# A change to a kernel

A Trainium2 kernel in raw Bass. Each change is traced through the code before it is run; then its result is given, and at the end why.

## The inputs

From the reference program:

~~~python
D_MODEL = 1024
BATCH = 1
SEQ = 256
DEPTH = 1
N_META = 16
D_SSD = D_MODEL
D_CONF = D_MODEL
D_MIX = D_SSD + D_CONF
SSD_HEADDIM = 64
SSD_HEADS = D_SSD // SSD_HEADDIM
SSD_GROUPS = 4
SSD_HPG = SSD_HEADS // SSD_GROUPS
SSD_STATE = 128
SSD_CONV = 4
SSD_CHUNK = 128
D_XBC = D_SSD + 2 * SSD_GROUPS * SSD_STATE
CONF_KERNEL = 31
D_IN = D_SSD + D_XBC + SSD_HEADS + 2 * D_CONF
PEER_HEADS = 8
PEER_NKEYS = 128
PEER_EXPERTS = PEER_NKEYS * PEER_NKEYS
PEER_DKEY = 256
PEER_TOPK = 16
PEER_BLOCK = 256
EPS = 1e-5
DEPTH_2 = 2
CHUNK = 64
Q_BLOCK = 128
N_MIXERS = 3
NEG_INF = -1e30
REL_BUCKETS = 32
REL_MAX_DIST = 128
REL_HEADS = 16
D_FF = 2816
A_HEADS = 8
A_HD = 64
A_VD = 2 * A_HD
B_HEADS = 16
B_Q_RANK = 256
B_KV_RANK = 256
B_VD = 64
IDX_HEADS = 8
IDX_DIM = 64
TOPK_MAX = 256
C_Q_HEADS = 16
C_KV_HEADS = 2
C_GROUP = C_Q_HEADS // C_KV_HEADS
C_HD = 64
WINDOW = 128
WINDOW_CHUNKS = -(-WINDOW // CHUNK)
C_BEHIND = WINDOW_CHUNKS * CHUNK
_drawn_inputs = setup_inputs
def setup_inputs(seed=0):
    out = dict(first_inputs(seed))
    for name, value in second_inputs(seed + 1).items():
        if name != "x":
            out[name + "_2"] = value
    return out
def setup_inputs(seed=0):
    import zlib
    import numpy as np
    out = dict(_drawn_inputs(seed))
    spreads = {}
    factors = {'ssd_D': 2.938, 'conf_ln_b': 2.92, 'b_q_norm_2': 8.0}
    for name, (base, spread) in spreads.items():
        noise = np.random.default_rng([zlib.crc32(name.encode()), seed]).standard_normal(out[name].shape)
        drawn = base * np.exp(spread * noise) if base else spread * noise
        out[name] = __import__('jax').numpy.asarray(drawn.astype(out[name].dtype))
    for name, factor in factors.items():
        out[name] = (out[name] * factor).astype(out[name].dtype)
    return out
~~~

## The kernel

This version passes the check below. Parts that the changes do not touch are left out, as marked.

~~~python
from contextlib import ExitStack
import numpy as np
import concourse.bass as bass
from concourse import mybir
F32 = mybir.dt.float32
F32R = mybir.dt.float32r
BF16 = mybir.dt.bfloat16
U32 = mybir.dt.uint32
ALU = mybir.AluOpType
ACT = mybir.ActivationFunctionType
AX = mybir.AxisListType.X
P = 128
D = 1024
KD = D // P
SEQ = 256
META = 16
T = META + SEQ
RING = 4
FF_CHUNKS = 2816 // P
SLOT = KD * P
# ... lines 21 to 26 left out
HEADS = 16
GROUPS = 4
PEER_HEADS = 8
TOPK = 16
KEYS = 128
# ... lines 32 to 35 left out
REL = 528
UW = T + P
BUCKETS = 32
GATED_AT = HEADS * TILE_W + 4 * T + TILE_W + 3 * REL + HEADS * P + HEADS
# ... lines 40 to 51 left out
UNIT0, OUT0, UNITS, SPLIT0 = {}, {}, {}, {}
_u = _o = _v = 0
for _name, _units, _m, _outs, _nb in PHASES:
    UNIT0[_name], OUT0[_name], UNITS[_name], SPLIT0[_name] = _u, _o, _units, _v
# ... lines 56 to 66 left out
    _c += _n
N_VEC = _c
# ... lines 69 to 75 stand in the diff
def shape_constants():
    i = np.arange(P)
    con = np.zeros((P, N_CON), np.float32)
    put = lambda name, m: con.__setitem__((slice(None), slice(CON[name], CON[name] + m.shape[1])), m)
# ... lines 80 to 82 left out
    put("mean_256", np.full((P, P), 1 / 256))
    put("mean_64", (i[:, None] // 64 == i[None, :] // 64) / 64)
    put("mean_128", np.full((P, P), 1 / P))
    put("upper", i[:, None] <= i[None, :])
# ... lines 87 to 94 stand in the diff
    mask = np.concatenate(see, axis=1).astype(np.float32)
    rel = np.arange(REL) - (T - 1)
    n = np.abs(rel)
    half, exact = BUCKETS // 2, BUCKETS // 4
    large = exact + (np.log(np.maximum(n, 1).astype(np.float32) / np.float32(exact))
                     / np.float32(np.log(128 / exact)) * np.float32(half - exact)).astype(np.int32)
    bucket = np.where(rel > 0, half, 0) + np.where(n < exact, n, np.minimum(large, half - 1))
# ... lines 102 to 108 stand in the diff
        def sb(name, shape, dt=F32):
# ... lines 110 to 126 stand in the diff
        sq = sb("sq", [P, KD, T])
        rstd = sb("rstd", [P, T])
        std = sb("std", [P, T])
        with nc.sbuf_tensor("ring_lo", [P, RING, SLOT], F32R) as ring_lo:
# ... lines 131 to 136 left out
        top_i = sb("top_i", [P, 2, TOPK], U32)
        top_a = sb("top_a", [P, 2, TOPK], U32)
        ps = ctx.enter_context(nc.psum_tensor("ps", [P, 8, 512], F32))
        ident = con[:, CON["ident"]:CON["ident"] + P]
        def C(name, n=P):
            return con[:, CON[name]:CON[name] + n]
# ... lines 143 to 149 stand in the diff
        KEY_CHUNKS = [(0, P), (P, P), (2 * P, META)]
        class Carve:
            def __init__(self, base, size):
                self.base, self.at, self.size = base, 0, size
            def __call__(self, *shape):
                n = int(np.prod(shape))
                v = self.base[:, self.at:self.at + n]
                self.at += n
                assert self.at <= self.size, (self.at, self.size)
                if len(shape) == 2:
                    v = v.rearrange("p (a b) -> p a b", b=shape[1])
                elif len(shape) == 3:
                    v = v.rearrange("p (a b c) -> p a b c", b=shape[1], c=shape[2])
                return v
        def bc(v, axis, n):
            shape = list(v.shape)
            shape.insert(axis, n)
            return v.unsqueeze(axis).broadcast_to(shape)
        def at(v, i):
            if isinstance(i, int):
                return v[:, i]
            return v[:, bass.ds(i, 1)].rearrange("p a n -> p (a n)")
        vec_loaded, con_loaded, h_loaded = sem("vec_loaded"), sem("con_loaded"), sem("h_loaded")
        slot_loaded = [sem(f"slot_loaded_{i}") for i in range(RING)]
        unit_done = sem("unit_done")
        acc_free = sem("acc_free")
# ... lines 176 to 183 left out
            def link(ins):
                count[0] += 1
                ins.then_inc(step, 1)
                eng.wait_ge(step, count[0])
# ... lines 188 to 199 left out
        slot_t = sb("slot_t", [P, 3, SEQ])
        onehot = slot_t[0:BUCKETS, :, :].rearrange("p a t -> p (a t)")[:, 0:REL]
        rel_w = slot_t[0:BUCKETS, :, :].rearrange("p a t -> p (a t)")[:, REL:REL + HEADS]
        with nc.sbuf_tensor("mixer_part", [P, P * SEQ - REL - 2 * KD * HEADS], F32):
            with nc.sbuf_tensor("w_dt_hi", [P, KD, HEADS], F32R) as w_dt_hi:
                with nc.sbuf_tensor("w_dt_lo", [P, KD, HEADS], F32R) as w_dt_lo:
                    pass
        with nc.sbuf_tensor("before", [P, GATED_AT], F32):
            with nc.sbuf_tensor("gated_hi", [P, FF_CHUNKS, T], F32R) as gated_hi:
                with nc.sbuf_tensor("gated_lo", [P, FF_CHUNKS, T], F32R) as gated_lo:
                    with nc.sbuf_tensor("o_hi", [P, KD, T], F32R) as o_hi:
                        with nc.sbuf_tensor("o_lo", [P, KD, T], F32R) as o_lo:
                            with nc.sbuf_tensor("w_heads_hi", [P, KD, 8], F32R) as w_heads_hi:
                                with nc.sbuf_tensor("w_heads_lo", [P, KD, 8], F32R) as w_heads_lo:
                                    pass
        big = sb("big", [P, P * SEQ])
        m1 = Carve(big, P * SEQ)
# ... lines 217 to 220 left out
        xbc = m1(16, T)
# ... lines 222 to 224 left out
        conf = mix[:, KD:2 * KD, :]
# ... lines 226 to 231 left out
        b_tok = m1(2, GROUPS * P)
        conv_at = m1.at
        ecs, dec_l = m1(2, 512), m1(2, 512)
        gate_at = m1.at
# ... lines 236 to 241 stand in the diff
        m1.at = gate_at
        gate_std = m1(GROUPS, SEQ)
        m1.at = conv_at
        conv = m1(4, T)
# ... lines 246 to 251 left out
        hid = big[:, :].rearrange("p (i t) -> p i t", t=SEQ)
        m2 = Carve(big, P * SEQ)
        y_tok = m2(2, D)
        m2.at = P * SEQ - HEADS * (SEQ + KEYS + 2 * KEYS)
        q_t = m2(16, SEQ)
        keys_t = m2(16, KEYS)
# ... lines 258 to 273 stand in the diff
        mask = m3(1, TILE_W)
        top = m3.at
# ... lines 276 to 283 left out
        m3.at = GATED_AT + 2 * (FF_CHUNKS + KD) * T
# ... lines 285 to 292 left out
        m3.at = GATED_AT + 2 * (FF_CHUNKS + KD) * T + 2 * KD * 8 + 3 * D
# ... lines 294 to 296 left out
        m3.at = top
# ... lines 298 to 313 left out
        m3.at = turn_at
        pb_odd = m3(2, SOFT_W)
        assert m3.at <= turn_at + T + SEQ + 16 + 4 * SEQ
        m3.at = GATED_AT + 2 * (FF_CHUNKS + KD) * T + 2 * KD * 8
# ... lines 318 to 333 left out
        mean_mm, centred, csq_done, cstd_done, ln_in, mix_ready = [
            sem(n) for n in ("mean_mm", "centred", "csq_done", "cstd_done", "ln_in", "mix_ready")]
# ... lines 336 to 348 stand in the diff
            sem(n) for n in ("rel_loaded", "u_mm", "u_copied", "u_spread", "mask_loaded", "bias_loaded", "bias_ready")]
        silu_ready, gated_ready = sem("silu_ready"), sem("gated_ready")
# ... lines 351 to 365 left out
        b_logits, b_soft_in, b_exp, b_p_ready, b_turned, b_copied, b_o_mm = [
            sem(n) for n in ("b_logits", "b_soft_in", "b_exp", "b_p_ready", "b_turned", "b_copied", "b_o_mm")]
# ... lines 368 to 375 stand in the diff
        def part_high(eng, name, it, c):
            u = UNIT0[name] + c
            eng.wait_ge(slot_loaded[u % RING], (it + (u // RING + 1)) * 16)
            nc.scalar.activation(w_hi[:, u % RING, :], ring[:, u % RING, :], ACT.Copy).then_inc(hi_done, 1)
        def part_low(eng, name, it, c):
            u, v = UNIT0[name] + c, SPLIT0[name] + c
            eng.wait_ge(hi_done, it * 4 + (v + 1))
            eng.tensor_tensor(ring_lo[:, u % RING, :], ring[:, u % RING, :], w_hi[:, u % RING, :].bitcast(F32),
                              ALU.subtract).then_inc(split_done, 1)
# ... lines 385 to 390 left out
        def _(sp):
            def load_unit(name, i, s):
                w = a[name]
# ... lines 394 to 405 stand in the diff
            sp.dma_start(con[:, :], a["con"]).then_inc(con_loaded, 16)
            sp.dma_start(w_dt.rearrange("p k c -> p (k c)"), a["w_dt"]).then_inc(wdt_loaded, 16)
            for s in range(2):
                load_unit("xbc", s, s)
            sp.dma_start(onehot, a["onehot"]).then_inc(rel_loaded, 16)
            sp.dma_start(rel_w, a["rel"]).then_inc(rel_loaded, 16)
# ... lines 412 to 439 stand in the diff
            sp.wait_ge(u_spread, 16)
            skewed = bias_rows[:, P - 1:P - 1 + P * (REL - 1)].rearrange("h (q r) -> q h r", r=REL - 1)
            sp.dma_start(bias[:, :, 0:TILE_1], skewed[:, :, P:P + TILE_1]).then_inc(bias_loaded, 16)
            sp.dma_start(bias[:, :, TILE_1:TILE_W], skewed[:, :, 0:T]).then_inc(bias_loaded, 16)
# ... lines 444 to 447 left out
            for i, (part, n) in enumerate([(p, k) for p, n in (("b_lat", 4), ("b_idx", 1), ("b_uq", 9), ("b_uv", 2))
                                           for k in range(n)]):
                u = UNIT0["b_in"] + i
                sp.wait_ge(unit_done, u - RING + 1)
# ... lines 452 to 459 left out
        def _(pe):
# ... lines 461 to 482 left out
            def normed(c0, c1=T):
                return lambda k: hw_hi[:, k, c0:c1], lambda k: hw_lo[:, k, c0:c1]
# ... lines 485 to 494 left out
            def loop_8(name, parts, n, norm=None, c0=0, first=0, last=None):
                u0, o0 = SPLIT0[name], OUT0[name]
                if not first and not norm:
                    pe.wait_ge(acc_free, o0)
                if norm:
                    for s in range(RING):
                        pe.wait_ge(acc_free, o0 + s - 3)
                        if norm == "ffn1" and s == 0:
                            ffn1_first(u0, acc_bank(s, n), *parts)
                            continue
                        split(u0 + s + 1, s, acc_bank(s, n), *parts, normed_before=8 * NORM[norm] if s == 0 else None)
                        if s == 0:
                            summed_stats(norm, c0)
                with pe.Fori(1 if norm else first, last or UNITS[name] // RING) as it:
                    for s in range(RING):
                        pe.wait_ge(acc_free, it * 4 + (o0 + s - 3))
                        split(it * 4 + (u0 + s + 1), s, acc_bank(s, n), *parts)
# ... lines 512 to 557 left out
                    nc.tensor.matmul(ps[0:n, 4, a0:a0 + HEADS], C("upper")[0:n, 0:n], r, start=True, stop=True)
                    nc.tensor.matmul(ps[0:n, 4, a0 + HEADS:a0 + 2 * HEADS], C("later")[0:n, 0:n], r, start=True, stop=True)
                    last = nc.tensor.matmul(ps[:, 4, a0 + 2 * HEADS:a0 + 3 * HEADS], C("ones")[0:n, :], r, start=True, stop=True)
# ... lines 561 to 607 left out
            def mix_step(i):
# ... lines 609 to 611 left out
                for r in range(4):
                    hd = 4 * g + r
                    p0, c0 = (r % 2) * 64, (1 + r // 2) * P
                    dst = ps[p0:p0 + 64, (7, 3)[i % 2], c0:c0 + P]
# ... lines 616 to 702 left out
            for t in range(2):
                for b in range(4):
                    i = 4 * t + b
                    pe.wait_ge(acc_free, OUT0["query"] + (16 if t else 4 * b + 4))
                    if i >= 2:
                        pe.wait_ge(s_done, i - 1)
                    for j in range(4):
                        last = nc.tensor.matmul(ps[:, 5 + i % 2, j * P:(j + 1) * P], q_t[:, 4 * b + j, t * P:(t + 1) * P],
# ... lines 711 to 737 stand in the diff
                pe.wait_ge(hid_split, it * 4 + (s + 1))
# ... lines 739 to 745 stand in the diff
                last.then_inc(unit_done, 1)
            for s in range(RING):
                up_unit(0, s, s == 0, False)
            with pe.Fori(1, UNITS["up"] // RING - 1) as it:
                for s in range(RING):
                    up_unit(it, s, False, False)
            for s in range(RING):
                up_unit(UNITS["up"] // RING - 1, s, False, s == RING - 1)
            for j in range(KD):
# ... lines 755 to 761 stand in the diff
                n = 8 * NORM["ffn1"]
# ... lines 763 to 809 left out
            def spread_qk(i):
                hd, part = i // 2, i % 2
# ... lines 812 to 814 left out
                rows = pair_rows[:, row:row + 2, :].rearrange("p a n -> p (a n)")
# ... lines 816 to 887 left out
            nc.tensor.matmul(ps[:, 2, 0:2], C("ones")[0:64, :], small[0:64, 0, 0:2], start=True, stop=True).then_inc(lam_mm, 1)
# ... lines 889 to 1106 left out
        def _(dve):
# ... lines 1108 to 1122 left out
            def low(name, c, it=0):
                part_low(V_, name, it, c)
# ... lines 1125 to 1260 left out
            def keep_state(c):
                dve.wait_ge(state_mm, c + 1)
                for half in range(2):
                    dst = state[:, c, half * 512:(half + 1) * 512]
# ... lines 1265 to 1273 left out
            def decay_in(i):
                c, g = 1 + i // 4, i % 4
                dve.wait_ge(x_mm, i + 1)
                dst = dec_l[:, i % 2, :].rearrange("p (r l) -> p r l", l=P)
# ... lines 1278 to 1283 left out
            def decay_out(i):
                dve.wait_ge(dec_done, i + 1)
                dst = dec_l[:, i % 2, :].rearrange("p (r l) -> p r l", l=P)
# ... lines 1287 to 1343 left out
            for e in range(16):
                V_.tensor_tensor(q_t[:, e, :], result("query", e, SEQ), rstd[:, META:T], ALU.mult).then_inc(acc_free, 1)
                if e:
                    low("query", e + 2)
                if e < KD:
                    V_.scalar_tensor_tensor(sq[:, e, META:T], h[:, e, META:T], V("norm_ffn", e), rstd[:, META:T],
                                            ALU.mult, ALU.mult).then_inc(xn_raw, 1)
            dve.wait_ge(xn_raw, KD)
            for k in range(KD):
                link(V_.tensor_copy(hw_hi[:, k, META:T], sq[:, k, META:T]))
                V_.tensor_tensor(hw_lo[:, k, META:T], sq[:, k, META:T], hw_hi[:, k, META:T].bitcast(F32),
                                 ALU.subtract).then_inc(xn_ready, 1)
            def top16(values, places, src):
                for r in range(2):
                    v, ix = values[:, 8 * r:8 * r + 8], places[:, 8 * r:8 * r + 8]
                    step(V_.max(v, src))
# ... lines 1360 to 1463 stand in the diff
                V_.tensor_tensor(hid_parts[:, 2 + b, :], at(hid, it * 4 + c), hid_parts[:, b, :].bitcast(F32),
                                 ALU.subtract).then_inc(hid_split, 1)
# ... lines 1466 to 1480 left out
            link(V_.tensor_tensor(hw_lo[:, :, 0:META], scaled, hw_hi[:, :, 0:META].bitcast(F32), ALU.subtract))
            link(V_.tensor_tensor(meta_sq, h_meta, h_meta, ALU.mult))
            for s in range(UNITS["up"] - RING, UNITS["up"]):
# ... lines 1484 to 1496 stand in the diff
                V_.scalar_tensor_tensor(hw_lo[:, k, META:T], h[:, k, META:T], gain_1[:, k:k + 1], hw_hi[:, k, META:T].bitcast(F32),
                                        ALU.mult, ALU.subtract).then_inc(hw_ready, 1)
# ... lines 1499 to 1566 left out
            def norm_qk(i):
                hd, part = i // 2, i % 2
# ... lines 1569 to 1776 left out
        def _(act):
# ... lines 1778 to 1786 left out
            def high(name, c, it=0):
                part_high(act, name, it, c)
# ... lines 1789 to 1841 left out
            def tap_product(n):
                for at_step in range(made[0], min(made[0] + n, len(POOL_TILES) * POOL_STEPS)):
# ... lines 1844 to 1853 left out
                    for k in range(2 * p, min(2 * p + 2, CONF_TAPS)):
                        dst = (products[:, p % 2, :] if p else tap_sums)[:, (k % 2) * SEQ:(k % 2 + 1) * SEQ]
# ... lines 1856 to 1901 left out
            for k in range(KD):
                act.wait_ge(centred, k + 1)
                A_(hid_sq(k), conf[:, k, :], ACT.Square).then_inc(csq_done, 1)
            act.wait_ge(mean_mm, 2)
            A_(std[:, 0:SEQ], ps[:, 4, 0:SEQ], ACT.Sqrt, bias=eps[EPS_1]).then_inc(cstd_done, 1)
            for k in range(KD):
                act.wait_ge(ln_in, k + 1)
                A_(mix[:, KD + k, :], conf[:, k, :], ACT.Silu, bias=V("ln_b", k), scale=V("ln_g", k)).then_inc(mix_ready, 1)
            for k in range(KD):
                act.wait_ge(acc_free, OUT0["mix_out"] + k + 1)
                A_(sq[:, k, META:T], h[:, k, META:T], ACT.Square).then_inc(sq_ready, 1)
                if 5 <= k < 7:
                    high("query", k - 5)
            high("query", 2)
            root("peer", META, EPS_1)
# ... lines 1917 to 1958 stand in the diff
                for s in range(RING):
                    high("up", s + 2, it)
                    hidden_high(it, s + 2)
            A_(table_in, eps[EPS_2], ACT.Sqrt)
            for s in range(UNITS["up"] - RING, UNITS["up"]):
                high("up", s + 2)
                if s + 2 < UNITS["up"]:
# ... lines 1966 to 1972 stand in the diff
                A_(sq[:, k, META:T], h[:, k, META:T], ACT.Square).then_inc(sq_ready, 1)
            def ffn(f, c0):
                high(f"ffn{f}_in", 2)
                if f == 1:
                    act.wait_ge(stat_ready, NORM["ffn1"] + 1)
                    A_(std[:, 0:META], ps[:, 4, 0:META], ACT.Sqrt, bias=eps[EPS_2])
                    A_(std[:, META:T], ps[:, 4, META:T], ACT.Sqrt, bias=eps_both).then_inc(std_ready, 1)
                    A_(q_a[:, 0, 0:SEQ], ps[:, 5, 0:SEQ], ACT.Sqrt, bias=eps[EPS_1]).then_inc(h_ready, 1)
# ... lines 1981 to 2023 left out
            def a_exp(hd):
                act.wait_ge(soft_in, hd + 1)
                c = 16 + 12 * (hd % 2)
                for m in range(2):
                    s = soft[:, 2 * (hd % 2) + m, :]
                    for r, (a0, a1) in enumerate(((0, TILE_1), (TILE_1, TILE_W))):
                        i = c + 2 * m + r
                        ins = A_(s[:, a0:a1], s[:, a0:a1], ACT.Exp, bias=small[:, 0, i + 4:i + 5],
                                 accum_out=small[:, 0, i + 8:i + 9])
# ... lines 2033 to 2191 left out
            for j in range(KD):
                if j < 4:
                    high("b_out", j + 4)
                elif j < 6:
                    high("ffn4_in", j - 4)
                act.wait_ge(acc_free, OUT0["b_out"] + j + 1)
                A_(sq[:, j, META:T], h[:, j, META:T], ACT.Square).then_inc(sq_ready, 1)
# ... lines 2199 to 2204 stand in the diff
            nc.gpsimd.memset(group_mean, 0.0).then_inc(pads_clear, 1)
            pool.wait_ge(pads_clear, 3)
            nc.gpsimd.tensor_copy(group_mean[:, GROUPS - 1:GROUPS], C("mean_256", 1)).then_inc(pads_clear, 1)
            for e in range(UNITS["xbc"] + 10):
                part_low(nc.gpsimd, "xbc", 0, e)
            for c in range(2):
# ... lines 2211 to 2213 left out
                nc.gpsimd.tensor_tensor(xdtd[0:n, c, :].rearrange("p (h d) -> p h d", d=64),
                                        xdt[0:n, c, :].rearrange("p (h d) -> p h d", d=64),
                                        bc(cum[0:n, c, HEADS:2 * HEADS], 2, 64), ALU.mult).then_inc(xdtd_done, 1)
# ... lines 2217 to 2235 left out
            for i in range(8):
# ... lines 2237 to 2243 left out
                nc.gpsimd.tensor_tensor(cs_c[:, i % 2, :].rearrange("p (r l) -> p r l", l=P),
                                        ecs[:, i % 2, :].rearrange("p (r l) -> p r l", l=P),
                                        bc(xbc[:, 12 + g, t0:t0 + P], 1, 4), ALU.mult).then_inc(cs_done, 1)
                tap_add(2)
            tap_add(len(POOL_TILES) * POOL_STEPS - added[0])
            def sum_squares(norm, c0):
                at0 = (KD - 1) * SUMMED[norm]
                for k in range(1, KD):
                    pool.wait_ge(sq_ready, 8 * NORM[norm] + k + 1)
                    if k > 1:
# ... lines 2254 to 2267 stand in the diff
            nc.gpsimd.memset(head_mean[:, :], 0.0).then_inc(means_made, 1)
            pool.wait_ge(means_made, 1)
# ... lines 2270 to 2276 left out
            nc.gpsimd.tensor_copy(head_mean[:, KD - 1:KD], C("mean_128", 1)).then_inc(means_made, 1)
# ... lines 2278 to 2311 left out
def layout(i):
# ... lines 2313 to 2347 left out
    a["vec"] = np.concatenate([
# ... lines 2349 to 2352 left out
        np.tile(f["a_qk_norm_2"][0], (1, 2)).T, pad(f["a_lambda_2"][0].T), f["a_subln_2"][0][:, None],
# ... lines 2354 to 2368 left out
~~~

## The check

Each version is built for the chip and then run in the instruction-level simulator with its race detector on. The run must end, and the outputs must be finite and agree with the reference within bounds. A version can fail by a data race, a semaphore race, a deadlock, NaN or inf, wrong values, a read of memory that it has not written, or a refusal by the build. The simulator fills memory that was never written with NaN and refuses most reads of bytes that still belong to an earlier tile.

## Change 1, to the kernel above

~~~diff
--- before.py
+++ after.py
@@ -69,7 +69,7 @@
 CON = {}
 _c = 0
 for _name, _n in [("ident", P), ("mean_d", P), ("ones", P), ("mean_256", P), ("mean_64", P),
-                  ("mean_128", P), ("upper", P), ("later", P), ("causal", P), ("iota", P), ("iota_8", 16), ("eps", 2)]:
+                  ("mean_128", P), ("upper", P), ("later", P), ("causal", P), ("iota", P), ("eps", 2), ("place", 2), ("token", 2)]:
     CON[_name] = _c
     _c += _n
 N_CON = _c
@@ -87,8 +87,9 @@
     put("later", i[:, None] > i[None, :])
     put("causal", np.where(i[:, None] <= i[None, :], 0, NEG))
     put("iota", np.broadcast_to(i, (P, P)))
-    put("iota_8", np.broadcast_to(8 * np.arange(16), (P, 16)))
     put("eps", np.broadcast_to([EPS_1, EPS_2], (P, 2)))
+    put("place", np.broadcast_to([KEYS * SEQ, SEQ], (P, 2)))
+    put("token", np.stack([i, P + i], 1))
     chunk = np.concatenate([np.zeros(META), 1 + np.arange(SEQ) // 64])
     see = [np.where(chunk[None, :w] <= chunk[META + P * t:META + P * (t + 1), None], 0, NEG)
            for t, w in ((0, TILE_1), (1, T))]
@@ -102,7 +103,9 @@
     onehot = (np.arange(BUCKETS)[:, None] == bucket[None, :]).astype(np.float32)
     return con, mask, onehot
 def build(nc, a, out):
-    h_spill = nc.dram_tensor("h_spill", (P, KD, SEQ), F32, kind="Internal").ap()
+    gates = nc.dram_tensor("gates", (KEYS * KEYS * SEQ, 1), F32, kind="Internal").ap()
+    gate_pairs = gates.rearrange("(n e p t) o -> n p e (t o)", e=2, p=P, t=SEQ)
+    gate_units = gates.rearrange("(e p t) o -> e p (t o)", p=P, t=SEQ)
     bias_rows = nc.dram_tensor("bias_rows", (HEADS, P * REL), F32, kind="Internal").ap()
     u_table = nc.dram_tensor("u_table", (HEADS, REL), F32, kind="Internal").ap()
     with ExitStack() as ctx:
@@ -110,17 +113,10 @@
             return ctx.enter_context(nc.sbuf_tensor(name, shape, dt))
         def sem(name):
             return ctx.enter_context(nc.semaphore(name))
-        with nc.sbuf_tensor("router", [P, KD * T], F32) as router:
-            pass
-        with nc.sbuf_tensor("hot_keys_2", [P, 2, 8, P], F32) as hot_b:
-            pass
         h = sb("h", [P, KD, T])
-        with nc.sbuf_tensor("high_digit", [P, P, 16], F32) as high_digit:
-            with nc.sbuf_tensor("diff", [P, 2, 8, P], F32) as diff:
-                pass
         hw_hi = sb("hw_hi", [P, KD, T], F32R)
         hw_lo = sb("hw_lo", [P, KD, T], F32R)
-        with nc.sbuf_tensor("hots", [P, KD * T], F32) as hots:
+        with nc.sbuf_tensor("router", [P, KD * T], F32) as router:
             pass
         with nc.sbuf_tensor("hid_parts", [P, 4, SEQ], F32R) as hid_parts:
             pass
@@ -143,7 +139,7 @@
         def V(name, j=0, rows=P):
             return vec[0:rows, VEC[name] + j:VEC[name] + j + 1]
         eps = {EPS_1: con[:, CON["eps"]:CON["eps"] + 1], EPS_2: con[:, CON["eps"] + 1:CON["eps"] + 2]}
-        TURN_AT = 28
+        EXP_AT = [min(7 + 13 * g // 2 + 4, UNITS["down"] - 4) for g in range(2 * PEER_HEADS)]
         LOW_ROUNDS = (0, 1, 2, 4, 5)
         SOFT_W = 2 * P + 3 * P
         SOFT_TILES = ((0, TILE_1), (2 * P, 2 * P + T))
@@ -236,6 +232,7 @@
         cs_c = m1(2, 512)
         products = m1(2, 512)
         group_mean = m1(1, GROUPS - 1 + P)[:, 0, :]
+        blank = m1(1, SEQ)[:, 0, :]
         m1_end = m1.at
         m1.at = state_at
         state = m1(2, D)
@@ -258,16 +255,15 @@
         SAFE = m2.at // SEQ // RING
         scores = m2(2, HEADS, KEYS)
         rt = Carve(router, KD * T)
+        gate = rt(2, P)
+        slot = rt(2, P).bitcast(U32)
         top_v, top_f = rt(2, TOPK), rt(2, TOPK)
+        pos_f, place, top_0, gate_sum = rt(2, TOPK), rt(1, TOPK)[:, 0, :], rt(1, HEADS)[:, 0, :], rt(1, HEADS)[:, 0, :]
+        rt.at = RING * SEQ
+        gate_tile = rt(RING, SEQ)
+        rt.at = RING * SEQ
         cand = rt(TOPK, TOPK)
-        pick_a, pick_b = rt(TOPK, TOPK), rt(TOPK, TOPK)
-        pos_f = rt(2, TOPK)
-        exp_1, exp_2, gate = rt(2, P), rt(2, P), rt(2, P)
-        gsum = rt(2, PEER_HEADS)
-        ht = Carve(hots, KD * T)
-        hot_a = ht(2, 8, P)
-        zeros = ht(1, P)[:, 0, :]
-        exp_high, exp_low = rt(2, P), rt(2, P)
+        pick = rt(TOPK, 2, TOPK)
         m3 = Carve(big, P * SEQ)
         bias = m3(HEADS, TILE_W)
         up_a, up_b = m3(2, T), m3(2, T)
@@ -336,13 +332,13 @@
         conf_done, tap_products, tap_added = sem("conf_done"), sem("tap_products"), sem("tap_added")
         keys_loaded, s_mm, s_done, xn_ready = [
             sem(n) for n in ("keys_loaded", "s_mm", "s_done", "xn_ready")]
-        gate_in, gate_exp, route_turned = [
-            sem(n) for n in ("gate_in", "gate_exp", "route_turned")]
+        gate_in, gate_exp, gate_ready = [
+            sem(n) for n in ("gate_in", "gate_exp", "gate_ready")]
+        blank_made, blanked = sem("blank_made"), sem("blanked")
+        scattered = [sem(f"scattered_{t}") for t in range(2)]
+        gate_loaded = [sem(f"gate_loaded_{s}") for s in range(RING)]
         y_tok_ready, y_tok_half = sem("y_tok_ready"), sem("y_tok_half")
-        gates_mm, gated_hid, y_acc = sem("gates_mm"), sem("gated_hid"), sem("y_acc")
-        slots_ready = sem("slots_ready")
-        hot_dve, hot_act, hot_diff, hot_abs = [
-            sem(n) for n in ("hot_dve", "hot_act", "hot_diff", "hot_abs")]
+        gated_hid, y_acc = sem("gated_hid"), sem("y_acc")
         meta_loaded = sem("meta_loaded")
         u_saved = sem("u_saved")
         rel_loaded, u_mm, u_copied, u_spread, mask_loaded, bias_loaded, bias_ready = [
@@ -368,8 +364,8 @@
         part_mm, score_step = sem("part_mm"), sem("score_step")
         hi_done = sem("hi_done")
         split_done = sem("split_done")
-        hid_hi_done, hid_split, h_spilled, h_back, xn_raw, gated_raw, gated_hi_done, hwf_ready = [
-            sem(n) for n in ("hid_hi_done", "hid_split", "h_spilled", "h_back", "xn_raw", "gated_raw", "gated_hi_done", "hwf_ready")]
+        hid_hi_done, hid_split, xn_raw, gated_raw, gated_hi_done, hwf_ready = [
+            sem(n) for n in ("hid_hi_done", "hid_split", "xn_raw", "gated_raw", "gated_hi_done", "hwf_ready")]
         def hid_sq(k):
             return glu[:, k, 0:SEQ]
         block = ctx.enter_context(nc.Block())
@@ -394,12 +390,20 @@
                 m, c = w.shape[2], w.shape[3]
                 src = w[i] if isinstance(i, int) else w[bass.ds(i, 1)].rearrange("a p k c -> (a p) k c")
                 sp.dma_start(ring[:, s, 0:m * c], src.rearrange("p k c -> p (k c)")).then_inc(slot_loaded[s], 16)
-            def stream(name, first=0, last=None):
+            def clear_pair(n):
+                dst = gate_pairs[n] if isinstance(n, int) else gate_pairs[bass.ds(n, 1)].rearrange("a p e t -> (a p) e t")
+                sp.dma_start(dst, bc(blank, 1, 2)).then_inc(blanked, 16)
+            def stream(name, first=0, last=None, pair0=None):
                 u0, n = UNIT0[name], UNITS[name]
                 with sp.Fori(first, last or n // RING) as it:
                     for s in range(RING):
                         sp.wait_ge(unit_done, it * RING + (u0 + s - RING + 1))
                         load_unit(name, it * RING + s, s)
+                        if pair0 is not None:
+                            clear_pair(it * RING + (pair0 + s))
+            def load_gate(i, s):
+                src = gate_units[i] if isinstance(i, int) else gate_units[bass.ds(i, 1)].rearrange("a p t -> (a p) t")
+                sp.dma_start(gate_tile[:, s, :], src).then_inc(gate_loaded[s], 16)
             sp.dma_start(h[:, :, META:T], a["x"]).then_inc(h_loaded, 16)
             sp.dma_start(h[:, :, 0:META], a["meta"]).then_inc(h_loaded, 16)
             sp.dma_start(vec[:, :], a["vec"]).then_inc(vec_loaded, 16)
@@ -412,28 +416,34 @@
             for s in range(2, RING):
                 load_unit("xbc", s, s)
             sp.dma_start(w_heads[:, :, :].rearrange("p k c -> p (k c)"), a["w_heads"]).then_inc(rel_loaded, 16)
-            stream("xbc", 1)
-            for name in ("conf", "z"):
-                stream(name)
+            sp.wait_ge(blank_made, 1)
+            stream("xbc", 1, None, -RING)
+            stream("conf", 0, None, 12)
+            stream("z", 0, None, 28)
             for i in range(UNITS["mix_out"]):
                 half, j = i // KD, i % KD
                 u = UNIT0["mix_out"] + i
                 sp.wait_ge(unit_done, u - RING + 1)
                 load_unit("mix_out", 2 * j + half, u % RING)
-            stream("query", 0, 2)
+                clear_pair(36 + i)
+            stream("query", 0, 2, 52)
             sp.wait_ge(hw_ready, 8 * NORM["peer"] + 8)
             sp.dma_start(keys_t.rearrange("p k c -> p (k c)"), a["keys"]).then_inc(keys_loaded, 16)
-            stream("query", 2, 3)
-            sp.wait_ge(acc_free, OUT0["mix_out"] + KD)
-            sp.dma_start(h_spill, h[:, :, META:T]).then_inc(h_spilled, 16)
+            stream("query", 2, 3, 52)
             stream("query", 3)
             stream("down")
+            for t in range(2):
+                sp.wait_ge(scattered[t], 16 * PEER_HEADS * TOPK)
+            for s in range(RING):
+                load_gate(s, s)
             stream("up", 0, 1)
-            sp.wait_ge(gates_mm, SEQ // 8)
-            sp.wait_ge(h_spilled, 16)
-            sp.dma_start(h[:, :, META:T], h_spill).then_inc(h_back, 16)
             sp.dma_start(h[:, :, 0:META], a["meta_2"]).then_inc(meta_loaded, 16)
-            stream("up", 1)
+            with sp.Fori(1, UNITS["up"] // RING) as it:
+                for s in range(RING):
+                    sp.wait_ge(unit_done, it * RING + (UNIT0["up"] + s - RING + 1))
+                    load_unit("up", it * RING + s, s)
+                    sp.wait_ge(gated_hid, it * RING + (s - RING + 1))
+                    load_gate(it * RING + s, s)
             stream("ffn1_in", 0, 1)
             sp.wait_ge(y_acc, KD)
             sp.dma_start(mask[:, 0, :], a["mask"]).then_inc(mask_loaded, 16)
@@ -711,27 +721,7 @@
                                                 keys_t[:, 4 * b + j, :], start=True, stop=True)
                     last.then_inc(s_mm, 1)
             pe.wait_ge(xn_ready, KD)
-            loop_8("down", normed(META), SEQ, last=TURN_AT)
-            pe.wait_ge(gate_in, 2)
-            for i, v in enumerate((exp_1, exp_high, gate, exp_low)):
-                for t in range(2):
-                    dst = ps[:, 4 + (2 * i + t) // 4, ((2 * i + t) % 4) * P:((2 * i + t) % 4 + 1) * P]
-                    last = nc.tensor.transpose(dst, v[:, t, :], ident)
-            last.then_inc(route_turned, 1)
-            loop_8("down", normed(META), SEQ, first=TURN_AT)
-            pe.wait_ge(acc_free, OUT0["up"])
-            for n in range(SEQ // 8):
-                b = n % 2
-                pe.wait_ge(hot_dve, n + 1)
-                pe.wait_ge(hot_act, n + 1)
-                if n >= 2:
-                    pe.wait_ge(gated_hid, n - 1)
-                for i in range(8):
-                    last = nc.tensor.matmul(ps[:, 2 * b + i // 4, (i % 4) * P:(i % 4 + 1) * P], hot_b[:, b, i, :],
-                                            hot_a[:, b, i, :], start=True, stop=True)
-                last.then_inc(gates_mm, 1)
-            pe.wait_ge(acc_free, OUT0["ffn1_in"])
-            pe.wait_ge(gated_hid, SEQ // 8)
+            loop_8("down", normed(META), SEQ)
             def up_unit(it, s, start, stop):
                 b = s % PARTS
                 pe.wait_ge(split_done, it * 4 + (SPLIT0["up"] + s + 1))
@@ -739,7 +729,7 @@
                 for t in range(2):
                     for part, weight in ((b, w_hi), (b, ring_lo), (2 + b, w_hi)):
                         for half in range(2):
-                            last = nc.tensor.matmul(ps[:, 2 * t + half, :], hid_parts[:, part, t * P:(t + 1) * P],
+                            last = nc.tensor.matmul(ps[:, 4 + 2 * t + half, :], hid_parts[:, part, t * P:(t + 1) * P],
                                                     weight[:, s, half * 512:(half + 1) * 512],
                                                     start=start and (part, weight) == (b, w_hi),
                                                     stop=stop and part == 2 + b)
@@ -755,7 +745,7 @@
                 pe.wait_ge(y_tok_ready, j // 4 + 1)
                 pe.wait_ge(y_tok_half, j // 4 + 1)
                 for t in range(2):
-                    last = nc.tensor.transpose(ps[:, 4 + j // 2, (j % 2) * SEQ + t * P:(j % 2) * SEQ + (t + 1) * P],
+                    last = nc.tensor.transpose(ps[:, j // 2, (j % 2) * SEQ + t * P:(j % 2) * SEQ + (t + 1) * P],
                                                y_tok[:, t, j * P:(j + 1) * P], ident)
                 last.then_inc(y_acc, 1)
             def ffn1_first(u0, bank_out, hi, lo):
@@ -1360,104 +1350,47 @@
                     step(V_.max_index(ix, v, src))
                     if r == 0:
                         step(V_.match_replace(src, v, src, TAKEN))
-            def lookup(dst, place, table, pick):
-                step(V_.tensor_tensor(pick, bc(place, 2, TOPK), bc(C("iota", TOPK), 1, TOPK), ALU.is_equal))
-                step(V_.tensor_tensor(pick, pick, bc(table, 1, TOPK), ALU.mult))
-                step(V_.tensor_reduce(dst, pick, AX, ALU.add))
             results, ahead = [0], [2]
             def step(ins):
                 link(ins)
                 results[0] += 1
-                if results[0] % 4 == 0 and ahead[0] < RING * SAFE + 2:
+                if results[0] % 4 == 0 and ahead[0] < RING * SAFE:
                     low("down", ahead[0])
                     ahead[0] += 1
+            def finish_gate(g):
+                hd, t = g // 2, g % 2
+                span = slice(hd * TOPK, (hd + 1) * TOPK)
+                dve.wait_ge(gate_exp, g + 1)
+                step(V_.reciprocal(gate_sum[:, g:g + 1], gate_sum[:, g:g + 1]))
+                V_.tensor_scalar(gate[:, t, span], gate[:, t, span], gate_sum[:, g:g + 1], None, ALU.mult).then_inc(gate_ready, 1)
             dve.wait_ge(xn_ready, KD)
-            dve.wait_ge(h_spilled, 16)
-            link(V_.memset(zeros, 0.0))
-            for t in range(2):
-                dve.wait_ge(s_done, 4 * t + 4)
-                for hd in range(PEER_HEADS):
-                    for half in range(2):
-                        top16(top_v[:, half, :], top_i[:, half, :], scores[:, t, 2 * hd + half, :])
-                    step(V_.tensor_copy(top_f[:, :, :], top_i[:, :, :]))
-                    step(V_.tensor_tensor(cand, bc(top_v[:, 0, :], 2, TOPK), bc(top_v[:, 1, :], 1, TOPK), ALU.add))
-                    span = slice(hd * TOPK, (hd + 1) * TOPK)
-                    top16(gate[:, t, span], top_a[:, 0, :], cand.rearrange("p a b -> p (a b)"))
-                    step(V_.tensor_scalar(top_a[:, 1, :], top_a[:, 0, :], 15, None, ALU.bitwise_and))
-                    step(V_.tensor_scalar(top_a[:, 0, :], top_a[:, 0, :], 4, None, ALU.logical_shift_right))
-                    step(V_.tensor_copy(pos_f[:, :, :], top_a[:, :, :]))
-                    lookup(exp_1[:, t, span], pos_f[:, 0, :], top_f[:, 0, :], pick_a)
-                    lookup(exp_2[:, t, span], pos_f[:, 1, :], top_f[:, 1, :], pick_b)
-            g3 = gate.rearrange("p t (h k) -> p (t h) k", k=TOPK)
-            less = cand.rearrange("p a b -> p (a b)")
-            g_in = less.rearrange("p (g k) -> p g k", k=TOPK)
-            link(V_.tensor_tensor(g_in, g3, g3[:, :, 0:1].broadcast_to([P, TOPK, TOPK]), ALU.subtract))
-            V_.tensor_copy(g3, g_in).then_inc(gate_in, 1)
-            low_u = less.bitcast(U32).rearrange("p (t s) -> p t s", s=P)
-            dve.wait_ge(gate_in, 1)
-            link(V_.tensor_copy(low_u, exp_2))
-            link(V_.tensor_scalar(low_u, low_u, 7, None, ALU.bitwise_and))
-            link(V_.tensor_copy(exp_low, low_u))
-            link(V_.tensor_tensor(exp_high, exp_2, exp_low, ALU.subtract))
-            assert ahead[0] <= RING * TURN_AT - 2
-            while ahead[0] < RING * TURN_AT - 2:
+            for g in range(2 * PEER_HEADS):
+                hd, t = g // 2, g % 2
+                span = slice(hd * TOPK, (hd + 1) * TOPK)
+                if g < 2:
+                    dve.wait_ge(s_done, 4 * t + 4)
+                for half in range(2):
+                    top16(top_v[:, half, :], top_i[:, half, :], scores[:, t, 2 * hd + half, :])
+                step(V_.tensor_tensor(top_f, top_i[:, :, :], bc(C("place", 2), 2, TOPK), ALU.mult))
+                step(V_.tensor_tensor(cand, bc(top_v[:, 0, :], 2, TOPK), bc(top_v[:, 1, :], 1, TOPK), ALU.add))
+                top16(gate[:, t, span], top_a[:, 0, :], cand.rearrange("p a b -> p (a b)"))
+                step(V_.tensor_scalar(top_0[:, g:g + 1], gate[:, t, hd * TOPK:hd * TOPK + 1], -1.0, None, ALU.mult))
+                V_.tensor_scalar(top_a[:, 1, :], top_a[:, 0, :], 15, None, ALU.bitwise_and).then_inc(gate_in, 1)
+                dve.wait_ge(gate_in, g + 1)
+                step(V_.tensor_scalar(top_a[:, 0, :], top_a[:, 0, :], 4, None, ALU.logical_shift_right))
+                step(V_.tensor_copy(pos_f, top_a[:, :, :]))
+                step(V_.tensor_tensor(pick, bc(pos_f.rearrange("p h k -> p k h"), 3, TOPK),
+                                      bc(bc(C("iota", TOPK), 1, 2), 1, TOPK), ALU.is_equal))
+                step(V_.tensor_tensor(pick, pick, bc(top_f, 1, TOPK), ALU.mult))
+                step(V_.tensor_reduce(place, pick.rearrange("p k h j -> p k (h j)"), AX, ALU.add))
+                step(V_.tensor_scalar(slot[:, t, span], place, C("token", 2)[:, t:t + 1], None, ALU.add))
+                if g:
+                    finish_gate(g - 1)
+            finish_gate(2 * PEER_HEADS - 1)
+            assert ahead[0] <= RING * SAFE
+            while ahead[0] < UNITS["down"] + 2:
                 low("down", ahead[0])
                 ahead[0] += 1
-            dve.wait_ge(gate_exp, 1)
-            sums = gsum.rearrange("p t h -> p (t h)")
-            link(V_.tensor_reduce(sums, g3, AX, ALU.add))
-            link(V_.reciprocal(sums, sums))
-            V_.tensor_tensor(g3, g3, bc(sums, 2, TOPK), ALU.mult).then_inc(gate_in, 1)
-            for s in range(4):
-                low("down", RING * TURN_AT - 2 + s)
-            dve.wait_ge(route_turned, 1)
-            flat = slot_t.rearrange("p a t -> p (a t)")
-            low_keys = std[:, 0:SEQ]
-            V_.tensor_copy(flat[:, 0:512], ps[:, 4, :])
-            V_.tensor_copy(flat[:, 512:768], ps[:, 5, 0:256])
-            V_.tensor_copy(low_keys, ps[:, 5, 256:512]).then_inc(slots_ready, 1)
-            dve.wait_ge(slots_ready, 1)
-            gate_low = ps[:, 4:8, :].rearrange("p b (t k) -> p (b t) k", k=8)
-            def low_digits(q):
-                toks = slice(64 * q, 64 * q + 64)
-                v = gate_low[:, toks, :]
-                link(V_.tensor_tensor(v, bc(low_keys[:, toks], 2, 8), bc(C("iota", 8), 1, 64), ALU.is_equal))
-                link(V_.tensor_tensor(v, v, bc(slot_t[:, 2, toks], 2, 8), ALU.mult))
-            for q in range(4):
-                low("down", RING * TURN_AT + 2 + q)
-                low_digits(q)
-            with dve.Fori(TURN_AT + 1, UNITS["down"] // RING) as it:
-                for s in range(RING):
-                    low("down", s + 2, it)
-            def high_digits(q):
-                at_tok = 64 * (q % 2)
-                link(V_.tensor_tensor(high_digit[:, at_tok:at_tok + 64, :], bc(slot_t[:, 1, 64 * q:64 * q + 64], 2, 16),
-                                      bc(C("iota_8", 16), 1, 64), ALU.is_equal))
-            def one_hots(n):
-                if n >= 2:
-                    dve.wait_ge(gates_mm, n - 1)
-                at_tok = 8 * (n % 16)
-                V_.tensor_tensor(hot_b[:, n % 2, :, :].rearrange("p t (a k) -> p t a k", k=8),
-                                 bc(high_digit[:, at_tok:at_tok + 8, :], 3, 8), bc(gate_low[:, 8 * n:8 * n + 8, :], 2, 16),
-                                 ALU.mult).then_inc(hot_dve, 1)
-            def gate_hidden(n):
-                dve.wait_ge(gates_mm, n + 1)
-                v = hid[:, :, 8 * n:8 * n + 8]
-                b = n % 2
-                V_.tensor_tensor(v, v, ps[:, 2 * b:2 * b + 2, :].rearrange("p c (t i) -> p i (c t)", i=P),
-                                 ALU.mult).then_inc(gated_hid, 1)
-            dve.wait_ge(unit_done, UNIT0["up"])
-            high_digits(0)
-            one_hots(0)
-            one_hots(1)
-            high_digits(1)
-            for n in range(SEQ // 8):
-                gate_hidden(n)
-                if n in (8, 16):
-                    dve.wait_ge(hot_dve, n)
-                    high_digits(n // 8 + 1)
-                if n + 2 < SEQ // 8:
-                    one_hots(n + 2)
             def hidden_low(it, c):
                 dve.wait_ge(hid_hi_done, it * 4 + (c + 1))
                 b = c % PARTS
@@ -1484,13 +1417,12 @@
                 low("up", s + 2)
                 if s + 2 < UNITS["up"]:
                     hidden_low(0, s + 2)
-            dve.wait_ge(h_back, 16)
             dve.wait_ge(unit_done, UNIT0["up"] + UNITS["up"])
             for half in range(2):
-                V_.tensor_copy(y_tok[:, 1, half * 512:(half + 1) * 512], ps[:, 2 + half, :]).then_inc(y_tok_ready, 1)
+                V_.tensor_copy(y_tok[:, 1, half * 512:(half + 1) * 512], ps[:, 6 + half, :]).then_inc(y_tok_ready, 1)
             def add_y(j):
                 dve.wait_ge(y_acc, j // 2 * 2 + 2)
-                V_.tensor_tensor(h[:, j, META:T], ps[:, 4 + j // 2, (j % 2) * SEQ:(j % 2 + 1) * SEQ], h[:, j, META:T],
+                V_.tensor_tensor(h[:, j, META:T], ps[:, j // 2, (j % 2) * SEQ:(j % 2 + 1) * SEQ], h[:, j, META:T],
                                  ALU.add).then_inc(h_ready, 1)
             def first_lo(k):
                 dve.wait_ge(hw_high, KD + k + 1)
@@ -1917,42 +1849,32 @@
             for e in range(1, 16):
                 high("query", e + 2)
             act.wait_ge(u_saved, 16)
+            act.wait_ge(blanked, 16 * KEYS // 2)
             for i in range(8):
                 t, b = i // 4, i % 4
                 act.wait_ge(s_mm, i + 1)
                 A_(scores[:, t, 4 * b:4 * b + 4, :].rearrange("p j k -> p (j k)"), ps[:, 5 + i % 2, :], ACT.Copy).then_inc(s_done, 1)
-            def hots_act(n):
-                b = n % 2
-                rows = hot_a[:, b, :, :].rearrange("p i k -> p (i k)")
-                act.wait_ge(hot_diff, n + 1)
-                if n >= 2:
-                    act.wait_ge(gates_mm, n - 1)
-                A_(rows, diff[:, b, :, :].rearrange("p i k -> p (i k)") if n >= 2 else rows, ACT.Abs).then_inc(hot_abs, 1)
-                act.wait_ge(hot_abs, n + 1)
-                A_(rows, rows, ACT.Relu, bias=C("ones", 1), scale=-1.0).then_inc(hot_act, 1)
+            act.dma_start(bias_rows.rearrange("h (q r) -> h q r", r=REL), bc(u_table, 1, P)).then_inc(u_spread, 16)
             def hidden(first, last):
-                with act.Fori(first, last) as it:
-                    for s in range(RING):
-                        high("down", s + 2, it)
-                        act.wait_ge(unit_done, it * RING + (UNIT0["down"] + s + 1))
-                        A_(at(hid, it * RING + s), ps[:, s, 0:SEQ], ACT.Gelu).then_inc(acc_free, 1)
+                for i in range(first, last):
+                    high("down", i + 2)
+                    act.wait_ge(unit_done, UNIT0["down"] + i + 1)
+                    A_(hid[:, i, :], ps[:, i % RING, 0:SEQ], ACT.Gelu).then_inc(acc_free, 1)
             act.wait_ge(s_mm, 8)
-            hidden(0, TURN_AT - 1)
-            act.wait_ge(gate_in, 1)
-            g = gate.rearrange("p t k -> p (t k)")
-            A_(g, g, ACT.Exp).then_inc(gate_exp, 1)
-            hidden(TURN_AT - 1, P // RING - 1)
-            hots_act(0)
-            hots_act(1)
-            hidden(P // RING - 1, P // RING)
+            at_unit = 0
+            for g in range(2 * PEER_HEADS):
+                hd, t = g // 2, g % 2
+                hidden(at_unit, EXP_AT[g])
+                at_unit = EXP_AT[g]
+                act.wait_ge(gate_in, g + 1)
+                v = gate[:, t, hd * TOPK:(hd + 1) * TOPK]
+                A_(v, v, ACT.Exp, bias=top_0[:, g:g + 1], accum_out=gate_sum[:, g:g + 1]).then_inc(gate_exp, 1)
+            hidden(at_unit, UNITS["down"])
             def hidden_high(it, c):
                 if not (isinstance(it, int) and it * 4 + c < PARTS):
                     act.wait_ge(unit_done, it * 4 + (UNIT0["up"] + c - 1))
+                act.wait_ge(gated_hid, it * 4 + (c + 1))
                 A_(hid_parts[:, c % PARTS, :], at(hid, it * 4 + c), ACT.Copy).then_inc(hid_hi_done, 1)
-            act.dma_start(bias_rows.rearrange("h (q r) -> h q r", r=REL), bc(u_table, 1, P)).then_inc(u_spread, 16)
-            for n in range(2, SEQ // 8):
-                hots_act(n)
-            act.wait_ge(gated_hid, SEQ // 8)
             hidden_high(0, 0)
             hidden_high(0, 1)
             with act.Fori(0, UNITS["up"] // RING - 1) as it:
@@ -1966,7 +1888,7 @@
                     hidden_high(0, s + 2)
             act.wait_ge(unit_done, UNIT0["up"] + UNITS["up"])
             for half in range(2):
-                A_(y_tok[:, 0, half * 512:(half + 1) * 512], ps[:, half, :], ACT.Copy).then_inc(y_tok_half, 1)
+                A_(y_tok[:, 0, half * 512:(half + 1) * 512], ps[:, 4 + half, :], ACT.Copy).then_inc(y_tok_half, 1)
             for k in range(KD):
                 act.wait_ge(h_ready, k + 1)
                 A_(hw_hi[:, k, META:T], h[:, k, META:T], ACT.Copy, scale=gain_1[:, k:k + 1]).then_inc(hw_high, 1)
@@ -2199,6 +2121,7 @@
             ffn(4, META)
         @block.gpsimd
         def _(pool):
+            nc.gpsimd.memset(blank, 0.0).then_inc(blank_made, 1)
             nc.gpsimd.memset(glu[:, :, 0:CONF_TAPS - 1], 0.0).then_inc(pads_clear, 1)
             pool.wait_ge(con_loaded, 16)
             nc.gpsimd.tensor_copy(ident_bf[:, :], ident).then_inc(pads_clear, 1)
@@ -2254,14 +2177,25 @@
                         pool.wait_ge(sq_sum, at0 + k - 1)
                     nc.gpsimd.tensor_tensor(sq[:, 0, c0:T], sq[:, 0, c0:T], sq[:, k, c0:T], ALU.add).then_inc(sq_sum, 1)
             sum_squares("peer", META)
-            pool.wait_ge(slots_ready, 1)
-            for n in range(SEQ // 8):
-                if n == 2:
-                    pool.wait_ge(unit_done, UNIT0["up"])
-                if n >= 4:
-                    pool.wait_ge(hot_abs, n - 1)
-                nc.gpsimd.tensor_tensor((diff if n >= 2 else hot_a)[:, n % 2, :, :], bc(C("iota"), 1, 8),
-                                        bc(slot_t[:, 0, 8 * n:8 * n + 8], 2, P), ALU.subtract).then_inc(hot_diff, 1)
+            pool.wait_ge(blanked, 16 * KEYS // 2)
+            for g in range(2 * PEER_HEADS):
+                hd, t = g // 2, g % 2
+                pool.wait_ge(gate_ready, g + 1)
+                if hd:
+                    pool.wait_ge(scattered[t], 16 * TOPK * hd)
+                for k in range(hd * TOPK, (hd + 1) * TOPK):
+                    nc.gpsimd.indirect_dma_start(gates, bass.IndirectOffsetOnAxis(slot[:, t, k:k + 1], 0), gate[:, t, k:k + 1], None,
+                                                 compute_op=ALU.add).then_inc(scattered[t], 16)
+            def gate_hidden(it, s):
+                i = it * RING + s
+                pool.wait_ge(gate_loaded[s], it * 16 + 16)
+                nc.gpsimd.tensor_tensor(at(hid, i), at(hid, i), gate_tile[:, s, :], ALU.mult).then_inc(gated_hid, 1)
+            for s in range(RING):
+                gate_hidden(0, s)
+            pool.wait_ge(acc_free, OUT0["up"])
+            with pool.Fori(1, UNITS["up"] // RING) as it:
+                for s in range(RING):
+                    gate_hidden(it, s)
             pool.wait_ge(sq_ready, 8 * NORM["ffn1"] + KD)
             nc.gpsimd.memset(pair_mean[:, :], 0.0)
             nc.gpsimd.memset(q_mean[:, :], 0.0)
~~~

### Trace

1. Hunks in order.
- Constants: `iota_8` goes; `place` (32768, 256) and `token` arrive, with a DRAM tensor `gates` in place of `h_spill`.
- SBUF: `router` moves from under `h` to under `sq`; `hots`, `hot_b`, `high_digit` and `diff` go; `blank` is carved in `m1`. `EXP_AT` replaces `TURN_AT`.
- Router carve: `gate`, `slot`, small tables, `gate_tile`, `cand`, `pick`.
- Semaphores: `gate_ready`, `blank_made`, `blanked`, `scattered[2]`, `gate_loaded[4]` arrive; the `hot_*`, `gates_mm` and `h_back` group goes.
- SP: 64 clears of `gates`, then gate loads in `up`.
- PE: the gate matmuls go; `up` uses banks 4-7, the y transposes banks 0-3.
- DVE: a 16-trip routing loop with `finish_gate`. ACT: one Exp per trip at `EXP_AT[g]`. Pool: memset, 256 scatters, gating of `hid`.

2. Do the clears cover `gates`? It has 128*128*256 = 4194304 elements and a pair holds 2*128*256 = 65536, so there are 64 pairs. `stream("xbc", 1, None, -RING)` gives 0..11, `conf` 12..27, `z` 28..35, `mix_out` 36..51, `query` trips 0-1 52..59 and trip 2 60..63. That is 64*16 = 1024 = `16 * KEYS // 2`, the value that ACT and Pool wait for. The count is exact.

3. Can `blank` be overwritten while a clear reads it? The memset signals `blank_made` and SP waits for it. ACT waits for all of `blanked` before writing `scores` (words 28672..32767 of `big`). `q_t` and `keys_t` are written earlier, and the offset of `blank` depends on carve lines left out, so this stays open.

4. Does the carve fit? `gate` 256 + `slot` 256 + `top_v`, `top_f`, `pos_f` 96 + `place`, `top_0`, `gate_sum` 48 = 656, under 1024. `cand` takes 1024..1279 and `pick` 1280..1791. `gate_tile` takes 1024..2047, inside 2176. SP loads `gate_tile` only after both `scattered[t]` reach 2048, hence after the last `gate_ready` and the last use of `pick`. `hid_parts` (words 0..1023) is written after `gated_hid`, hence after the scatters read `gate` and `slot`. These overlays are ordered. The site of `meta_sq` is in lines left out.

5. Can scatters lose additions? In one DMA each partition has its own token, so the 128 indices differ. The 16 DMAs of one head name 16 different experts. Heads may repeat an expert, and `pool.wait_ge(scattered[t], 16 * TOPK * hd)` asks for 256*hd, the full total issued so far for that t. The Trainium skill's page on DMA requires unique indices inside one scatter and a completion wait between accumulates on the same bytes; both hold. The largest index, 127*32768 + 127*256 + 255 = 4194303, is in bounds and exact in fp32.

6. PSUM: `down` uses banks 0-3, scores 5-6, `up` 4-7. Score banks are drained before `hidden_high` on ACT, and PE's `hid_split` wait lies behind that. y copies read 4-7 while transposes write 0-3. `add_y` now reads banks 0-3, where `ffn1_first` may write; the order of `add_y` and `first_lo` calls is left out, so nothing is concluded.

7. The new loop on DVE. Does it meet ACT's schedule? A `low("down", c)` is issued on every fourth `step`, with `ahead` starting at 2. `top16` takes 5 steps (max, max_index, match_replace, max, max_index). One trip: 2*5 = 10, `top_f` 11, `cand` 12, `top16` 17, `top_0` 18, then the `gate_in` increment; shift 19, `pos_f` 20, `pick` twice 22, reduce 23, `slot` 24. `finish_gate` waits first, then adds one step. So trip g reaches the wait of `finish_gate(g - 1)` after 24(g+1) + (g-1) = 25g + 23 steps, and `ahead` is 2 + (25g+23)//4. The cap is `RING * SAFE`: `m2.at` is 28672, so SAFE is 28 and the cap 112, not reached.

8. ACT side: Exp g comes after `hidden(at_unit, EXP_AT[g])`, with EXP_AT[g] = 11 + 13g//2 up to 124. Each `hidden` unit waits for `unit_done` of that unit, which needs its low part on PE: `loop_8` calls `split` with the unit's count, and `ring_lo` is written only by `low` on DVE here.
- g=1: the wait is `gate_exp` >= 1 and ACT needs units 0..10. DVE has 48 steps, 12 lows, `ahead` 14. Satisfied.
- g=2: EXP_AT[1] = 17; 73 steps, `ahead` 20. Satisfied.
- g=8: EXP_AT[7] = 56; 223 steps, 55 lows, `ahead` 57. Satisfied.
- g=13: EXP_AT[12] = 89; 348 steps, 87, `ahead` 89. Equal, satisfied.
- g=14: EXP_AT[13] = 11 + 84 = 95; 373 steps, 93, `ahead` 95. Equal, satisfied.
- g=15: EXP_AT[14] = 11 + 91 = 102; 398 steps, 99, `ahead` 101. Lows 0..100 exist; unit 101 is needed and has none.

9. Could another line issue low 101? The starting two are those of `low("query", e + 2)` for e = 14, 15, spilling to `down` 0 and 1, which matches `ahead = [2]`. The catch-up `while ahead[0] < UNITS["down"] + 2` stands after the final `finish_gate`. Pool's printed `part_low` covers `xbc` and the ten units after it only. No printed line supplies 101. ACT waits for `unit_done` of unit 101, PE waits for its `split_done`, and DVE waits for `gate_exp` >= 15, which ACT issues later: a cycle.

10. Were it passed, `finish_gate(15)` would wait with 399 steps, still 99 lows and `ahead` 101, while EXP_AT[15] = 108 needs units through 107. The shortage there is seven lows, so a slip of one in the count would not save it.

11. The opposite direction: can DVE block on `hi_done` before `gate_in`? At `gate_in` of g=15 there are 392 steps, so the low index is 99; ACT's highs reach EXP_AT[15] + 1 = 109. This side is free.

12. Weighing. The open placements of `blank`, `meta_sq` and the `ffn1` bank order are only possible faults. The cycle at g=15 depends on fixed counts in printed lines and holds on every schedule. The forecast is that the kernel stops late in routing, with DVE, ACT and PE waiting on each other.

Verdict before the run: it deadlocks (chance of passing: 4 in 100).

### Result

The version deadlocked.

~~~text
DeadlockException: Deadlock detected!
simulate(): machine quiescent with 55 timeline(s) still parked — deadlock:
  core 0 I-10019: parked on SemWait { wait: SyncWait { sync_type: semaphore, id: 170, ant_name: Some("gate_exp"), wait_mode: sem_ge_imm, wait_value: Some(15), wait_reg: None }, receive_overhead_ns: 7 }
  core 0 I-12920: parked on SemWait { wait: SyncWait { sync_type: semaphore, id: 107, ant_name: Some("unit_done"), wait_mode: sem_ge_imm, wait_value: Some(174), wait_reg: None }, receive_overhead_ns: 8 }
[cut]
~~~

## Trying a fix

Step 8 found it: `gate_exp` at 15 is DVE's parked `finish_gate(14)`; `unit_done` at 174 is 72 earlier units plus 102, unit 101. `EXP_AT` outruns the lows. Repairing `EXP_AT` also covers step 10; moving the catch-up earlier would make low 128 await SP's `scattered`.

~~~diff
--- before.py
+++ after.py
@@ -140,5 +140,5 @@
             return vec[0:rows, VEC[name] + j:VEC[name] + j + 1]
         eps = {EPS_1: con[:, CON["eps"]:CON["eps"] + 1], EPS_2: con[:, CON["eps"] + 1:CON["eps"] + 2]}
-        EXP_AT = [min(7 + 13 * g // 2 + 4, UNITS["down"] - 4) for g in range(2 * PEER_HEADS)]
+        EXP_AT = [min(6 + 25 * g // 4, UNITS["down"] - 4) for g in range(2 * PEER_HEADS)]
         LOW_ROUNDS = (0, 1, 2, 4, 5)
         SOFT_W = 2 * P + 3 * P
~~~

Exp 14 now needs 93 units against `ahead` 101, and Exp 15 needs 99 against 101. An earlier Exp could starve DVE of highs before `gate_in`; that needs `EXP_AT[g]` at least (25g+17)//4, and the tightest trip, g=3, has 24 against 23. Both directions close on counts. The placement of `blank` and the order of `add_y` against `ffn1_first` rest on left-out lines and may still hide a race. Chance of passing: 70 in 100.

The patched version passed the check.

The run confirms that the retimed `EXP_AT` breaks the cycle. It cures the fault and gives up no part of the change: each Exp merely follows fewer `hidden` units. In the forecast, "the tightest trip, g=3" is one of four: g = 7, 11 and 15 also leave a margin of one. Lows issued inside `finish_gate` up to `EXP_AT[g]`, untried, could mend it instead. The patched version was not run on a chip.

## Why change 1 failed

An awaited increment must not depend on work that the waiting engine issues only after that wait. Before the change, DVE issued lows until `ahead` reached `RING * TURN_AT - 2`, 110, before its single `gate_exp` wait, and ACT's Exp followed only the 108 units of `hidden(0, TURN_AT - 1)`. The Trainium skill's page on debugging hangs names unsatisfiable semaphore waits as a cause, so a chip would hang too; not run.

The trace in hindsight. The trace's forecast was right. Steps 7 to 9 decided it and hold. Steps 3, 4 and 6 left placements open because carve lines and call order are left out. The patched version keeps those lines and met no fault in the simulator, which does not settle the chip. Step 10's shortage of seven lows recounts correctly, but the failing run stopped before reaching it.

To carry over. When one engine's work is interleaved by a step count and another's by a table of unit numbers, compare the two counts at every wait, the last trips above all where the table rises faster: here the counts, growing by 25/4 lows and 13/2 units per trip, first crossed at g = 15.
